# A change to a kernel

A Trainium2 kernel in raw Bass. Each change is traced through the code before it is run; then its result is given, and at the end why.

## The inputs

From the reference program:

~~~python
D_MODEL = 1024
BATCH = 1
SEQ = 256
DEPTH = 1
RET_HEADS = 4
RET_QK_DIM = 128
RET_V_DIM = 256
RET_CHUNK = 128
RET_QK_W = RET_HEADS * RET_QK_DIM
RET_V_W = RET_HEADS * RET_V_DIM
NA_HEADS = 8
NA_HEAD_DIM = 64
NA_W = NA_HEADS * NA_HEAD_DIM
GRID_W = 64
NA_WIN_ROWS = 8
NA_WIN_COLS = 16
NA_Q_BLOCK_COLS = 16
NA_K_BLOCK_COLS = 32
NA_REL_ROWS = 2 * NA_WIN_ROWS - 1
NA_REL_COLS = 2 * NA_WIN_COLS - 1
D_FF = 2816
RMS_EPS = 1e-6
ROPE_BASE = 10000.0
NEG_INF = -1e30
MIX_SPLITS = (RET_QK_W, RET_QK_W, RET_V_W, RET_V_W, NA_W, NA_W, NA_W, D_MODEL, D_MODEL)
MIX_IN_W = sum(MIX_SPLITS)
DEPTH_2 = 2
N_MIXERS = 2
N_A = (DEPTH_2 + 1) // 2
N_B = DEPTH_2 // 2
WIDTH = 3 * D_MODEL // 2
LRU_HEADS = 12
LRU_BLOCK = WIDTH // LRU_HEADS
CONV_A = 4
CONV_B = 3
LRU_C = 8.0
NORM_EPS = 1e-6
_drawn_inputs = setup_inputs
def setup_inputs(seed=0):
    out = dict(first_inputs(seed))
    for name, value in second_inputs(seed + 1).items():
        if name != "x":
            out[name + "_2"] = value
    return out
def setup_inputs(seed=0):
    import zlib
    import numpy as np
    out = dict(_drawn_inputs(seed))
    spreads = {}
    factors = {'na_rel_bias': 8.0,
     'ffn2_post_norm': 3.031,
     'norm_g_2': 3.491,
     'a_conv_b_2': 3.123,
     'a_gate_b_2': 8.0,
     'final_g_2': 2.836}
    for name, (base, spread) in spreads.items():
        noise = np.random.default_rng([zlib.crc32(name.encode()), seed]).standard_normal(out[name].shape)
        drawn = base * np.exp(spread * noise) if base else spread * noise
        out[name] = __import__('jax').numpy.asarray(drawn.astype(out[name].dtype))
    for name, factor in factors.items():
        out[name] = (out[name] * factor).astype(out[name].dtype)
    return out
~~~

## The kernel

This version passes the check below. Parts that the changes do not touch are left out, as marked.

~~~python
from contextlib import ExitStack
import numpy as np
import concourse.bass as bass
from concourse import mybir
F32 = mybir.dt.float32
F32R = mybir.dt.float32r
ALU = mybir.AluOpType
ACT = mybir.ActivationFunctionType
P = 128
S = 256
T = S // P
DM = 1024
KD = DM // P
FF = 2816
W2 = 1536
CH = W2 // P
RH, RQ, RV = 4, 128, 256
NH, ND = 8, 64
GW, GR = 64, S // 64
# ... lines 20 to 28 left out
BIG = 1e30
UNIT = 512
GROUP = 4 * UNIT
RING = 6
STAGES = [("f1_in", 22), ("f1_out", 11), ("mix_in", 26), ("na_out", 2), ("ret_out", 4), ("mix_out", 4),
          ("f2_in", 22), ("f2_out", 11), ("a_in", 12), ("a_out", 6), ("b_in", 24), ("b_out", 6)]
NG = sum(n for _, n in STAGES)
# ... lines 36 to 42 stand in the diff
    FIRST_ACC[_name] = sum(len(v) for k, v in ACC_READERS.items() if k in FIRST_ACC)
FILL_COUNTS = [("t1", 4), ("rk", 2), ("rs", 4), ("rp", 4),
               ("merged", 4), ("t2", 4), ("t3", 4),
               ("a_in", 4), ("t4", 4)]
FIRST_FILL = {name: sum(n for _, n in FILL_COUNTS[:i]) for i, (name, _) in enumerate(FILL_COUNTS)}
SPLIT_COUNTS = [("t1", 4), ("merged", 4), ("t2", 4), ("t3", 4), ("gate", 6), ("t4", 4)]
FIRST_SPLIT = {name: sum(n for _, n in SPLIT_COUNTS[:i]) for i, (name, _) in enumerate(SPLIT_COUNTS)}
WARM = 4
TILES = 11
TILES_BEFORE = {"f1_in": 0, "f2_in": TILES}
# ... lines 53 to 65 stand in the diff
            if _name == "ret_out":
                RELEASE.append(("ret", T))
            else:
                RELEASE.append(("acc", FIRST_ACC[_name] + (_g // 2 if _name.endswith("_in") else 0) + 1))
        else:
            RELEASE.append(("used", 1 + sum(kind == "used" for kind, _ in RELEASE)))
NORMS = [(0, False, 0.0, None), (1, True, 0.5, "f1_out"), (2, True, 1.0, "mix_out"), (3, True, 0.5, "f2_out"),
         (4, False, 1.0, "a_out"), (5, False, 1.0, "b_out")]
NEXT_GROUP = [FIRST_GROUP[name] for name in ("f1_in", "mix_in", "f2_in", "a_in", "b_in")] + [NG]
class Chain:
    def __init__(self, engine, semaphore):
        self.engine, self.semaphore, self.base, self.n = engine, semaphore, 0, 0
# ... lines 78 to 81 left out
def build(nc, first_in, weights, x_turned_in, x_in, gain0_in, gains, rot_in, colmask_in, dist_in, decay_in, lam_in, bias_in, gate_w_in,
          gate_b_in, conv_a_in, conv_ab_in, conv_b_in, out):
    with ExitStack() as ctx:
        base = nc.sbuf_base + (-nc.sbuf_base) % 32
        cursor = [base]
        def at(name, shape, dt, offset):
            return nc.alloc_sbuf_tensor_at(name, shape, dt, offset=offset)
# ... lines 89 to 94 left out
        def sem(name):
            return ctx.enter_context(nc.semaphore(name))
# ... lines 97 to 102 left out
        gains_at = cursor[0]
# ... lines 104 to 133 left out
        area = cursor[0] + (base - cursor[0]) % 1024
        temp_at = nc.sbuf_usable_end - 4 * T * DM - 64
        temp_at = temp_at() if callable(temp_at) else temp_at
# ... lines 137 to 174 left out
        dist = at("dist", [P, 2, T, S], F32, temp_at + 4096)
        bias_raw = at("bias_raw", [P, 2, GR, KB], F32, area + 61440)
        bias_m = at("bias_m", [P, 2, GR, KB], F32, area + 62464)
        neg_s = at("neg_s", [P, 2, P], F32, area + 63488)
        prob = at("prob", [P, 2, P], F32, temp_at)
        probT = at("probT", [P, 2, P], F32, temp_at + 1024)
        u = at("u", [P, CH, S], F32, area)
        ri = at("ri", [P, CH, 2, S], F32, area + 12288)
# ... lines 183 to 191 stand in the diff
        squares = at("squares", [P, 2, DM // 2], F32, area + 28672)
        b_gate = at("b_gate", [P, T, 256], F32, area)
        b_prod = at("b_prod", [P, 2, 2, T, P], F32, area + 2048)
        b_conv = at("b_conv", [P, S], F32, area + 6144)
        b_turned = at("b_turned", [P, 2, 4, T, QUADS, 32], F32, area + 32768)
        b_moved = at("b_moved", [P, 2, 4, T, QUADS, 32], F32, area + 40960)
        b_y = at("b_y", [P, 2, S], F32, area + 7168)
        acc = ctx.enter_context(nc.psum_tensor("acc", [P, T, 2, UNIT], F32))
        aux = ctx.enter_context(nc.psum_tensor("aux", [P, 4, UNIT], F32))
        landed = [sem(f"landed{i}") for i in range(RING)]
# ... lines 202 to 207 left out
        acc_full = [sem(f"acc_full{t}") for t in range(T)]
        acc_free_act = [sem(f"acc_free_act{t}") for t in range(T)]
        acc_free_dve = [sem(f"acc_free_dve{t}") for t in range(T)]
# ... lines 211 to 233 left out
        xn_ready = sem("xn_ready")
# ... lines 235 to 268 left out
        merged_ready = sem("merged_ready")
        gate_w_in_s = sem("gate_w_in_s")
        conv_head = sem("conv_head")
        g_full = sem("g_full")
        g_taken = sem("g_taken")
        iu_ready = sem("iu_ready")
# ... lines 275 to 281 stand in the diff
        yg_ready = sem("yg_ready")
        b_tile_turned = sem("b_tile_turned")
        b_lot_moved = [sem(f"b_lot_moved{i}") for i in range(3)]
        b_y_hi = sem("b_y_hi")
        b_y_lo = sem("b_y_lo")
        b_y_ready = sem("b_y_ready")
# ... lines 288 to 296 left out
        def wait_acc_free(pe, t, n):
            a = ACC_ORDER[:n].count("A")
            v = n - a
            if a:
                pe.wait_ge(acc_free_act[t], a)
            if v:
                pe.wait_ge(acc_free_dve[t], v)
# ... lines 304 to 310 stand in the diff
            def load_turned(j):
                sp.dma_start(x_turned[:, j].rearrange("p k q -> p (k q)"), x_turned_in[j]).then_inc(turned_landed[j], 16)
            def spread_nv():
                for t in range(T):
                    sp.wait_ge(acc_free_act[t], ACC_ORDER[:FIRST_ACC["mix_in"] + 1].count("A"))
                for b in range(NB):
                    for r in range(GR):
                        first = r % 2 * GW + KEY0[b]
                        sp.dma_start(nv_b[b][r * KB:(r + 1) * KB, :], nv[first:first + KB, r // 2, :])\
                            .then_inc(nv_spread, 16)
            load_turned(0)
            for j in range(2):
                sp.dma_start(raw[:, 0, j * UNIT:(j + 1) * UNIT], first_in[j]).then_inc(unit_landed[j], 16)
# ... lines 324 to 328 left out
            for g in range(1, 3):
                for half, done in enumerate((part_landed[g - 1], landed[g])):
                    part = slice(half * GROUP // 2, (half + 1) * GROUP // 2)
                    sp.dma_start(raw[:, g, part], weights[g - 1][:, part]).then_inc(done, 16)
            sp.dma_start(raw[:, 3, :], weights[2]).then_inc(landed[3], 16)
            for t in range(T):
                sp.dma_start(x[:, t], x_in[t * P:(t + 1) * P, :]).then_inc(x_landed[t], 16)
            for g in range(4, RING):
                sp.dma_start(raw[:, g, :], weights[g - 1]).then_inc(landed[g], 16)
            for g in range(RING, NG):
                kind, n = RELEASE[g - RING]
                sp.wait_ge({"used": group_used, "acc": acc_full[1], "acc0": acc_full[0], "ret": ret_acc_full, "pair": pair_full}[kind], n)
# ... lines 341 to 346 stand in the diff
                        for q in range(QUADS):
                            sp.dma_start(yr_moved[32 * q:32 * q + 32, :, 0, i, :], yr_turned[32 * i:32 * i + 32, :, 0, q, :])\
                                .then_inc(yr_landed[0], 16)
            for h in range(2):
                sp.wait_ge(xn_ready, 2 * 2 * 5 + h + 1)
                part = slice(h * DM // 2, (h + 1) * DM // 2)
                sp.dma_start(out[0:P, part], tmp[:, 0, part]).then_inc(stored, 16)
            sp.wait_ge(last_out_dve, 1)
            sp.dma_start(out[P:2 * P, DM // 2:], tmp[:, 1, DM // 2:]).then_inc(stored, 16)
            sp.wait_ge(stored, 16 * 2 * T)
        @block.gpsimd
        def _(pool):
# ... lines 359 to 367 left out
            def load_gains(n, post, pre):
                if post is not None:
                    pool.dma_start(gain_post[:], gains[post:post + 1, :].partition_broadcast(P)).then_inc(gains_in, 16)
                pool.dma_start(gain_pre[:], gains[pre:pre + 1, :].partition_broadcast(P)).then_inc(gains_in, 16)
            pool.wait_ge(landed[3], 16)
            for dst, src in ((colmask, colmask_in), (conv_a, conv_a_in), (conv_ab, conv_ab_in),
                             (conv_b, conv_b_in), (gate_b, gate_b_in), (rot, rot_in)):
                pool.dma_start(dst[:], src).then_inc(consts_in, 16)
# ... lines 376 to 409 left out
            def mask_bias(s):
# ... lines 411 to 415 left out
                g.tensor_tensor(bias_m[:, s % 2], bias_raw[:, s % 2],
                                colmask[:, KINDS[s % NB]].unsqueeze(1).to_broadcast([P, GR, KB]), ALU.add).then_inc(bias_ready, 1)
# ... lines 418 to 421 left out
            for n in range(2 * T):
                t = n % T
                pool.wait_ge(acc_free_dve[t], ACC_ORDER[:FIRST_ACC["mix_in"] + (2, 5)[n // T]].count("V"))
                g.tensor_tensor(stage[:, t], stage[:, t], rot_b[:, t], ALU.add).then_inc(rot_done, 1)
# ... lines 426 to 433 left out
            load_gains(2, 3, 4)
            pool.wait_ge(yr_tiles_turned, 2)
            for i in range(QUADS):
                for q in range(QUADS):
                    pool.dma_start(yr_moved[32 * q:32 * q + 32, :, 1, i, :], yr_turned[32 * i:32 * i + 32, :, 1, q, :])\
                        .then_inc(yr_landed[1], 16)
            pool.wait_ge(xn_ready, 12)
            load_gains(3, 5, 6)
# ... lines 442 to 455 stand in the diff
                buf = first // 2 % 2
                chunks = slice(first % 2 * 2, first % 2 * 2 + 2 * tiles)
                pool.wait_ge(b_tile_turned, first + tiles)
                if first >= 4 and first % 2 == 0:
                    pool.wait_ge(b_y_ready, first - 2)
                for i in range(QUADS):
                    for q in range(QUADS):
# ... lines 463 to 466 left out
        def _(act):
# ... lines 468 to 470 left out
            def round_group(g):
                act.wait_ge(landed[g % RING], 16 * (g // RING + 1))
                a.activation(w_hi[:, g % RING], raw[:, g % RING], ACT.Copy).then_inc(hi_done, 1)
# ... lines 474 to 481 left out
            def norm(n, post, factor, stage_name):
                def root(t, which):
                    c = which * 2 + t
                    scale = rstd0[:, t:t + 1] if n == 1 and which == 0 else 1.0
# ... lines 486 to 489 left out
                def first(t):
                    if post:
                        act.wait_ge(acc_full[t], FIRST_ACC[stage_name] + 1)
                        root(t, 0)
                def second(t):
                    if post:
                        act.wait_ge(x_ready, 2 * (n - 1) + t + 1)
                    else:
                        act.wait_ge(acc_free_dve[t], ACC_ORDER[:FIRST_ACC[stage_name] + 1].count("V"))
# ... lines 499 to 520 left out
            def opening():
# ... lines 522 to 533 left out
                def round_unit(j):
                    act.wait_ge(unit_landed[j], 16)
                    part = slice(j * UNIT, (j + 1) * UNIT)
                    a.activation(w_hi[:, 0, part], raw[:, 0, part], ACT.Copy).then_inc(unit_hi, 1)
                def round_half(g, half):
                    part = slice(half * GROUP // 2, (half + 1) * GROUP // 2)
# ... lines 540 to 561 left out
            def swiglu(which, normed):
                st = f"{which}_in"
                g0, c0, before = FIRST_GROUP[st], FIRST_ACC[st], TILES_BEFORE[st]
                prods0 = ACC_ORDER[:c0].count("V")
                def silu(j, par, t):
                    act.wait_ge(acc_full[t], c0 + 1 + j)
                    if not (isinstance(j, int) and j == 0 and prods0 == 0):
                        act.wait_ge(acc_free_dve[t], prods0 + j)
# ... lines 570 to 615 left out
            g0, c0 = FIRST_GROUP["mix_in"], FIRST_ACC["mix_in"]
# ... lines 617 to 640 left out
            for c in range(13):
                for t in range(T):
# ... lines 643 to 646 left out
                    act.wait_ge(acc_full[t], c0 + c + 1)
                    if c == 0:
                        act_frees(t, a.activation(nv[:, t], source, ACT.Copy))
                    elif c in (2, 3):
                        for half in range(2):
                            a.activation(nqk_part[:, t, half], acc[:, t, half, S:2 * S], ACT.Copy,
                                         scale=ND ** -0.5 if c == 3 else 1.0).then_inc(nqk_copied, 1)
                    elif c in (5, 6):
                        a.activation(rv_hi[:, t, (c - 5) * 512:(c - 4) * 512], source, ACT.Copy).then_inc(rv_hi_done, 1)
# ... lines 656 to 658 left out
                    elif c >= 9:
                        dst, col = (m_ret, c - 9) if c < 11 else (m_na, c - 11)
# ... lines 661 to 670 left out
                    if 13 <= slot < 13 + RH:
                        h = slot - 13
                        act.wait_ge(bank_free, FIRST_FILL["rs"] + h + 1)
                        a.activation(decay_hi[h][:], decay[:, h], ACT.Copy).then_inc(decay_hi_done, 1)
# ... lines 675 to 680 left out
            for t in range(T):
                act.wait_ge(yr_landed[t], 16 * MOVES)
                a.activation(yretT_hi[:, :, t * P:(t + 1) * P], yr_moved[:, :, t].rearrange("p c i b -> p c (i b)"),
                             ACT.Copy).then_inc(yr_hi, 1)
# ... lines 685 to 695 left out
            g0, c0, f0 = FIRST_GROUP["a_in"], FIRST_ACC["a_in"], FIRST_FILL["a_in"]
            def conv_start(f):
                if f < A_STRAIGHT:
                    act.wait_ge(bank_full, f0 + f + 1)
                else:
                    act.wait_ge(pair_full, f - A_STRAIGHT + 1)
                source = aux[:, f % 2] if f < A_STRAIGHT else pair_bank(f - A_STRAIGHT)
                for k in range(2):
                    ch = 2 * f + k
                    a.activation(u[:, ch], source[:, k * S:(k + 1) * S], ACT.Identity,
                                 bias=conv_ab[:, ch:ch + 1], scale=conv_a[:, ch, 3:4]).then_inc(conv_head, 1)
            def gates_of(ch):
                act.wait_ge(g_full, ch + 1)
                for k in range(2):
                    i = a.activation(ri[:, ch, k], aux[:, 2 + ch % 2, k * S:(k + 1) * S],
                                     ACT.Tanh if k else ACT.Sigmoid, bias=gate_b[:, ch, k:k + 1],
                                     scale=0.5 if k else 1.0)
                    if k == 1:
                        i.then_inc(g_taken, 1)
            def exp_tanh(ch):
                act.wait_ge(g_taken, ch + 1)
                a.activation(av[:, ch], ri[:, ch, 0], ACT.Exp, scale=lrate[:, ch:ch + 1]).then_inc(et_ready, 1)
# ... lines 718 to 724 stand in the diff
                a.activation(ri[:, 4 * m:4 * m + 4, 0], ri[:, 4 * m:4 * m + 4, 0], ACT.Sqrt,
                             bias=zero[:], scale=-1.0).then_inc(mult_ready, 1)
# ... lines 727 to 735 stand in the diff
            round_to(g0 + 5)
            stage_columns(1, 0)
            round_to(g0 + 6)
            stage_columns(0, 1)
            conv_start(0)
            conv_start(1)
            round_to(g0 + 7)
# ... lines 743 to 750 left out
            gates_of(2)
            gates_of(3)
            round_to(g0 + 10)
            conv_start(5)
            gates_of(4)
            gates_of(5)
# ... lines 757 to 786 stand in the diff
            round_to(FIRST_GROUP["b_in"] + 1)
            load_sqrt()
            norm(*NORMS[4])
            g0, c0 = FIRST_GROUP["b_in"], FIRST_ACC["b_in"]
            prods0 = ACC_ORDER[:c0].count("V")
            def b_gates(j, par, t):
                act.wait_ge(acc_full[t], c0 + 1 + j)
                act.wait_ge(acc_free_dve[t], prods0 + j)
                a.activation(b_gate[:, t, 0:P], acc[:, t, par, 2 * P:3 * P], ACT.Silu).then_inc(gate_ready[t], 1)
                a.activation(b_gate[:, t, P:2 * P], acc[:, t, par, 3 * P:4 * P], ACT.Copy).then_inc(gate_ready[t], 1)
            def b_hi(j):
                act.wait_ge(b_y_ready, 1 + j)
                a.activation(yT_hi[:, j, :], b_y[:, j % 2], ACT.Copy).then_inc(b_y_hi, 1)
# ... lines 800 to 819 left out
            def final_norm():
                act.wait_ge(acc_free_dve[0], ACC_ORDER[:FIRST_ACC["b_out"] + 1].count("V"))
                step(a.activation(tmp[:, 0], x[:, 0], ACT.Square, accum_out=sumsq[:, 2:3]))
                a.activation(std[:, 2:3], sumsq[:, 2:3], ACT.Sqrt, bias=eps1[:], scale=1.0 / DM).then_inc(pre_std, 1)
# ... lines 824 to 839 left out
        def _(dve):
# ... lines 841 to 847 left out
            def low_to(n):
                while split[0] < min(n, NG):
                    low_group(split[0], split[0] % RING)
                    split[0] += 1
            def low_half(g, half):
                assert split[0] == g
                slot, part = g % RING, slice(half * GROUP // 2, (half + 1) * GROUP // 2)
# ... lines 855 to 872 left out
            def norm(n, post, factor, stage_name):
                posts = {1: 0, 2: 1, 3: 2}
                after = NEXT_GROUP[n]
                for t in range(T):
# ... lines 877 to 879 left out
                    if post:
# ... lines 881 to 886 left out
                        i.then_inc(acc_free_dve[t], 1)
                        dve.wait_ge(acc_free_dve[t], ACC_ORDER[:FIRST_ACC[stage_name] + 1].count("V"))
                        v.scalar_tensor_tensor(x[:, t], tmp[:, t], factor, x[:, t], ALU.mult, ALU.add)\
                            .then_inc(x_ready, 1)
                    else:
                        dve.wait_ge(acc_full[t], FIRST_ACC[stage_name] + 1)
                        v.tensor_tensor(x[:, t], acc[:, t].rearrange("p h n -> p (h n)"), x[:, t], ALU.add)\
                            .then_inc(acc_free_dve[t], 1)
# ... lines 895 to 898 left out
                    for h in range(2):
                        part = slice(h * 512, (h + 1) * 512)
# ... lines 901 to 910 left out
            def opening():
# ... lines 912 to 921 left out
                def low_unit(j):
                    dve.wait_ge(unit_hi, j + 1)
                    part = slice(j * UNIT, (j + 1) * UNIT)
# ... lines 925 to 1030 left out
            g0, c0 = FIRST_GROUP["mix_in"], FIRST_ACC["mix_in"]
# ... lines 1032 to 1048 left out
            for c in range(13):
                for t in range(T):
# ... lines 1051 to 1078 left out
                    if c == 2:
                        if t == 0:
                            dve.wait_ge(pad_set, 2)
                        for half in range(2):
# ... lines 1083 to 1085 left out
                            for e in range(2):
                                rows = slice(64 * e, 64 * e + 64)
# ... lines 1088 to 1099 left out
                    if c in (5, 6):
                        part = slice((c - 5) * 512, (c - 4) * 512)
# ... lines 1102 to 1104 left out
                    if c in (7, 8):
                        dve.wait_ge(gate_ready[t], GATES_MIX + c - 6)
                        part = y_ret[:, t, (c - 7) * 512:(c - 6) * 512]
# ... lines 1108 to 1116 left out
                    if slot in (10, 11):
                        if t == 0:
                            dve.wait_ge(rq_landed, 16 * MOVES)
# ... lines 1120 to 1148 left out
                    if 0 <= s - 2 < UNITS and (s - 2) % NB == NB - 1:
                        p = (s - 2) // NB
                        dve.wait_ge(y_hi, p + 1)
                        for e in range(2):
                            rows, cols = slice(64 * e, 64 * e + 64), slice(e * S, (e + 1) * S)
# ... lines 1154 to 1156 left out
                    if 18 <= slot < 22:
                        h = slot - 18
                        dve.wait_ge(ret_sq, h + 1)
                        for tt in range(T):
                            part = y_ret[:, tt, h * RV:(h + 1) * RV]
# ... lines 1162 to 1165 left out
                    if slot == 22:
                        dve.wait_ge(ret_std_s, 1)
                        step(v.reciprocal(ret_rstd[:], ret_std[:]))
                        for tt in range(T):
                            for h in range(RH):
                                part = y_ret[:, tt, h * RV:(h + 1) * RV]
# ... lines 1172 to 1174 left out
            for t in range(T):
                dve.wait_ge(yr_hi, t + 1)
                cols = slice(t * P, (t + 1) * P)
                v.tensor_tensor(yretT_lo[:, :, cols], yr_moved[:, :, t].rearrange("p c i b -> p c (i b)"),
                                yretT_hi[:, :, cols].bitcast(F32), ALU.subtract).then_inc(yr_lo, 1)
            low_to(FIRST_GROUP["ret_out"] + 4)
            for t in range(T):
                dve.wait_ge(acc_full[t], FIRST_ACC["na_out"] + 1)
                dve.wait_ge(acc_free_act[t], ACC_ORDER[:FIRST_ACC["na_out"]].count("A"))
                v.scalar_tensor_tensor(m_na[:, t], m_na[:, t], 1.0, acc[:, t].rearrange("p h n -> p (h n)"),
                                       ALU.add, ALU.mult).then_inc(acc_free_dve[t], 1)
            for t in range(T):
                dve.wait_ge(acc_free_dve[t], ACC_ORDER[:FIRST_ACC["na_out"] + 1].count("V"))
# ... lines 1188 to 1190 left out
                for h in range(2):
                    part = slice(h * 512, (h + 1) * 512)
# ... lines 1193 to 1200 left out
                for h in range(2):
                    cols, chunks = slice(t * P, (t + 1) * P), slice(4 * h, 4 * h + 4)
                    take_lo("merged", 2 * t + h, xT_lo[:, chunks, cols], xT_hi[:, chunks, cols], heads_of(2 * t + h),
                            scale=0.5)
# ... lines 1205 to 1207 left out
            g0, c0, f0 = FIRST_GROUP["a_in"], FIRST_ACC["a_in"], FIRST_FILL["a_in"]
            def conv_rest(f):
                dve.wait_ge(conv_head, 2 * f + 2)
                source = aux[:, f % 2] if f < A_STRAIGHT else pair_bank(f - A_STRAIGHT)
                for lag in (1, 2, 3):
                    for k in range(2):
                        ch = 2 * f + k
# ... lines 1215 to 1218 left out
                i.then_inc(bank_free if f < A_STRAIGHT else pair_taken, 1)
            def with_rate(m):
# ... lines 1221 to 1223 left out
                v.scalar_tensor_tensor(ri[:, four, 1], av[:, four], 1.0, ri[:, four, 1], ALU.add, ALU.mult)\
                    .then_inc(q_ready, 1)
            def scans(m):
                four = slice(4 * m, 4 * m + 4)
                dve.wait_ge(mult_ready, m + 1)
                dve.wait_ge(q_ready, m + 1)
                step(v.scalar_tensor_tensor(ri[:, four, 1], ri[:, four, 1], 0.5, ri[:, four, 0], ALU.mult, ALU.mult))
# ... lines 1231 to 1249 stand in the diff
                dve.wait_ge(landed[g % RING], 16 * (g // RING + 1))
                v.tensor_copy(w_hi[:, g % RING], raw[:, g % RING]).then_inc(hi_done, 1)
                low_to(g + 1)
            a_out = FIRST_GROUP["a_out"]
            low_to(g0 + 6)
            conv_rest(0)
            conv_rest(1)
            low_to(g0 + 8)
            conv_rest(2)
            conv_rest(3)
            conv_rest(4)
# ... lines 1261 to 1293 stand in the diff
            low_to(FIRST_GROUP["b_in"] + 1)
            norm(*NORMS[4])
            g0, prods0 = FIRST_GROUP["b_in"], ACC_ORDER[:FIRST_ACC["b_in"]].count("V")
            gate0 = GATES_F2 + TILES
            def b_products(j, par, t):
                dve.wait_ge(gate_ready[t], j * 2 + (gate0 + 2))
                v.tensor_tensor(b_prod[:, par, :, t], acc[:, t, par, 0:2 * P].rearrange("p (c n) -> p c n", c=2),
                                b_gate[:, t].rearrange("p (c n) -> p c n", c=2), ALU.mult).then_inc(acc_free_dve[t], 1)
            def b_turn(j):
                p = j // 2
                for t in range(T):
                    dve.wait_ge(acc_free_dve[t], prods0 + 1 + j)
                if p >= 2 and j % 2 == 0:
                    dve.wait_ge(b_lot_moved[(p - 2) % 3], 16 * MOVES * ((p - 2) // 3 + 1))
# ... lines 1308 to 1311 left out
            def b_short_conv(j):
                lot = j // 2 + (j == CH - 1)
                dve.wait_ge(b_lot_moved[lot % 3], 16 * MOVES * (lot // 3 + 1))
# ... lines 1315 to 1321 left out
            def b_lo(j):
                dve.wait_ge(b_y_hi, 1 + j)
                v.tensor_tensor(yT_lo[:, j, :], b_y[:, j % 2], yT_hi[:, j, :].bitcast(F32), ALU.subtract).then_inc(b_y_lo, 1)
# ... lines 1325 to 1351 left out
            def final_norm():
                b_out = FIRST_ACC["b_out"]
                dve.wait_ge(gains_in, 128)
                dve.wait_ge(acc_full[0], b_out + 1)
                v.tensor_tensor(x[:, 0], acc[:, 0].rearrange("p h n -> p (h n)"), x[:, 0], ALU.add)\
                    .then_inc(acc_free_dve[0], 1)
                dve.wait_ge(pre_std, 2 * 5 + 1)
                step(v.reciprocal(rstd[:, 2:3], std[:, 2:3]))
                for h in range(2):
                    part = slice(h * DM // 2, (h + 1) * DM // 2)
                    v.scalar_tensor_tensor(tmp[:, 0, part], x[:, 0, part], rstd[:, 2:3], gain_pre[:, part],
                                           ALU.mult, ALU.mult).then_inc(xn_ready, 1)
                for h in range(2):
                    part = slice(h * DM // 2, (h + 1) * DM // 2)
                    if h == 0:
                        dve.wait_ge(half_full, 1)
                    else:
                        dve.wait_ge(acc_full[1], b_out + 1)
                    v.tensor_tensor(x[:, 1, part], acc[:, 1, h], x[:, 1, part], ALU.add).then_inc(x_half_ready, 1)
# ... lines 1371 to 1385 left out
        def _(pe):
# ... lines 1387 to 1448 left out
            def column_tile(g, par, t, before_half=None):
                for half in range(2):
                    if before_half:
                        before_half(half)
                    if t == 0:
                        pe.wait_ge(lo_done, g + (half + 1))
                    for unit in range(4):
                        i = product(acc[:, t, par], xT_hi, xT_lo, 4 * half + unit, t, (g + half) % RING, unit,
                                    half == 0 and unit == 0, half == 1 and unit == 3)
                    if t == 1 and half == 0:
                        i.then_inc(group_used, 1)
                i.then_inc(acc_full[t], 1)
# ... lines 1461 to 1486 left out
            def norm_transposes(n):
                def run(t):
                    for h in range(2):
                        pe.wait_ge(xn_ready, 4 * n + 2 * t + h + 1)
                        if FIRST_FILL[f"t{n}"]:
                            pe.wait_ge(bank_free, FIRST_FILL[f"t{n}"])
                        for c in range(4):
                            i = m.transpose(aux[:, 2 * t + h, c * P:(c + 1) * P],
                                            tmp[:, t, (4 * h + c) * P:(4 * h + c + 1) * P], ident[:])
                        i.then_inc(bank_full, 1)
                return run
            def out_stage(st, hi, lo, chunks, wait_chunk=lambda n: None, after_first=lambda: None, norm=None,
                          last=3, free=lambda t: None):
                groups = chunks // 2
                blocks = [(0, 1)] + [(n,) for n in range(2, groups - last)] + [tuple(range(groups - last, groups))]
                for block in blocks:
                    for t in range(T):
                        if block[0] == 0:
                            wait_acc_free(pe, t, FIRST_ACC[st])
                            free(t)
                        if st == "b_out" and t == 1 and block[-1] == groups - 1:
                            last_by_halves(st, block, hi, lo, chunks)
                            continue
                        for n in block:
                            if t == 0:
                                wait_chunk(n)
                            end = norm if t == 1 and n == groups - 1 else None
                            out_tile(st, n, t, hi, lo, chunks, acc_target, lambda t: (acc_full[t], 1),
                                     (lambda: norm_transposes(norm)(0)) if end else None)
                    if block[0] == 0:
                        after_first()
            def first_columns(n, st, in_last=None):
                run = norm_transposes(n)
# ... lines 1520 to 1543 left out
            g0, c0 = FIRST_GROUP["mix_in"], FIRST_ACC["mix_in"]
# ... lines 1545 to 1549 left out
            def pair_group(c, t):
                g = g0 + 2 * c + t
                pe.wait_ge(lo_done, g + 1)
                for half in range(2):
                    dst = acc[:, t, half]
# ... lines 1555 to 1586 left out
            def extras(slot):
# ... lines 1588 to 1591 left out
                if 12 <= slot < 16:
                    h = slot - 12
                    pe.wait_ge(bank_free, FIRST_FILL["rs"] + h)
                    if h == 0:
                        pe.wait_ge(rq_landed, 16 * MOVES)
# ... lines 1597 to 1600 left out
                if 18 <= slot < 22:
                    h = slot - 18
                    pe.wait_ge(bank_free, FIRST_FILL["rp"] + h)
                    if h == 0:
                        for t in range(T):
                            pe.wait_ge(acc_free_dve[t], ACC_ORDER[:c0 + 7].count("V"))
                    pe.wait_ge(decay_lo_done, h + 1)
                    cols = slice(h * RV, (h + 1) * RV)
                    for t in range(T):
                        dst, q = aux[:, 0, t * RV:(t + 1) * RV], slice(t * P, (t + 1) * P)
# ... lines 1611 to 1623 left out
            for c in (2, 3):
                for t in range(T):
                    wait_acc_free(pe, t, c0 + c)
                    pair_group(c, t)
                    extras(2 * c + t)
            for c in range(4, 13):
                for t in range(T):
                    wait_acc_free(pe, t, c0 + max(c - 1, 4))
                    column_tile(g0 + 2 * c, c % 2, t)
                    extras(2 * c + t)
            for t in range(T):
                wait_acc_free(pe, t, FIRST_ACC["na_out"])
# ... lines 1636 to 1655 left out
            for t in range(T):
                wait_acc_free(pe, t, FIRST_ACC["mix_out"])
# ... lines 1658 to 1664 left out
            g0, c0, f0 = FIRST_GROUP["a_in"], FIRST_ACC["a_in"], FIRST_FILL["a_in"]
            n_act = ACC_ORDER[:c0].count("A")
            def staged_transposes(c):
                for t in range(T):
                    pe.wait_ge(acc_free_act[t], n_act + c + 1)
# ... lines 1670 to 1677 left out
            def lru_gates(ch):
                if ch < 8:
                    pe.wait_ge(bank_free, f0 + ch // 2 + 1)
                else:
                    pe.wait_ge(pair_taken, ch // 2 - 3)
                if ch >= 2:
                    pe.wait_ge(g_taken, ch - 1)
                if ch == 0:
                    pe.wait_ge(gate_w_in_s, 16)
                for k in range(2):
                    i = m.matmul(aux[:, 2 + ch % 2, k * S:(k + 1) * S], gate_w[:, ch, k], u[:, ch], start=True, stop=True)
                i.then_inc(g_full, 1)
            def pair_product(b, half):
# ... lines 1691 to 1700 stand in the diff
                    m.matmul(dst, w_hi[:, slot, w], xT_hi[:, k, :], start=k == 0, stop=False)
                    m.matmul(dst, w_hi[:, slot, w], xT_lo[:, k, :], start=False, stop=False)
                    i = m.matmul(dst, w_lo[:, slot, w], xT_hi[:, k, :], start=False, stop=k == KD - 1)
                if half:
                    i.then_inc(pair_full, 1)
            first_columns(3, "a_in", lambda half: staged_transposes(0) if half else None)
            for b in range(A_PAIRS):
# ... lines 1708 to 1721 stand in the diff
            for j in range(2, CH):
                for t in range(T):
                    pe.wait_ge(acc_free_dve[t], n_dve + j - 1)
                    column_tile(g0 + 2 * j, j % 2, t)
            out_stage("b_out", yT_hi, yT_lo, CH, lambda n: pe.wait_ge(b_y_lo, 2 * n + 2))
def _stream(inputs):
    def columns(w, order):
        w = w.reshape(KD, P, -1)[:, :, order]
        w = w.reshape(2, 4, P, order.shape[0], UNIT).transpose(3, 0, 2, 1, 4)
        return w.reshape(-1, P, GROUP)
# ... lines 1732 to 1734 left out
    def rows(w):
        return w.reshape(-1, 2, P, DM).transpose(0, 2, 1, 3).reshape(-1, P, GROUP)
    def blocks(parts, width, at):
        each = at[1] // width
        return np.array([[p * at[1] + b * width + i for p in parts for i in range(width)] for b in range(each)])
    ff = blocks((0, 1), 256, (0, FF))
    mix_starts = {"rq": 0, "rk": 512, "rv": 1024, "rg": 2048, "nq": 3072, "nk": 3584, "nv": 4096,
                  "gr": 4608, "gn": 5632}
    mix = np.array([np.arange(mix_starts[n] + 512 * c, mix_starts[n] + 512 * (c + 1))
                    for n, c in (("nv", 0), ("rq", 0), ("rk", 0), ("rv", 0), ("rv", 1),
# ... lines 1745 to 1751 stand in the diff
        columns(a["ffn1_w_in"][0], ff), rows(a["ffn1_w_out"][0]), columns(a["w_mix_in"][0], mix[:2]),
# ... lines 1753 to 1758 stand in the diff
    padded = np.pad(rows, ((0, 0), (0, 0), (GW - 1 - REL_C // 2, GW - 1 - REL_C // 2)))
    p, b, e, r, c, key_r, key_c = np.ix_(range(NH // 2), range(NB), range(2), range(GR), range(QB), range(GR), range(KB))
    windows = padded[2 * p + e, key_r - r + GR - 1, np.array(KEY0)[b] + key_c - (b * QB + c) + GW - 1]
    return windows.reshape(UNITS, P, GR, KB)
def _by_chunk(v):
    v = np.asarray(v)
    return np.moveaxis(v.reshape(v.shape[:-1] + (CH, P)), (-1, -2), (0, 1))
# ... lines 1766 to 1811 left out
~~~

## The check

Each version is built for the chip and then run in the instruction-level simulator with its race detector on. The run must end, and the outputs must be finite and agree with the reference within bounds. A version can fail by a data race, a semaphore race, a deadlock, NaN or inf, wrong values, a read of memory that it has not written, or a refusal by the build. The simulator fills memory that was never written with NaN and refuses most reads of bytes that still belong to an earlier tile.

## Change 1, to the kernel above

~~~diff
--- before.py
+++ after.py
@@ -36,7 +36,7 @@
 FIRST_GROUP = {name: sum(n for _, n in STAGES[:i]) for i, (name, _) in enumerate(STAGES)}
 GROUPS = dict(STAGES)
 ACC_READERS = {"f1_in": "V" * 11, "f1_out": "V", "mix_in": "AVVVVVVVVAAAA", "na_out": "V", "mix_out": "V",
-               "f2_in": "V" * 11, "f2_out": "V", "a_in": "AA", "a_out": "V", "b_in": "V" * 12, "b_out": "V"}
+               "f2_in": "V" * 11, "f2_out": "V", "a_in": "AAVVV", "a_out": "V", "b_in": "V" * 12, "b_out": "V"}
 ACC_ORDER = "".join(ACC_READERS.values())
 FIRST_ACC = {}
 for _name in ACC_READERS:
@@ -53,13 +53,15 @@
 TURNS = (TILES + 1) // 2
 QUADS = P // 32
 MOVES = QUADS * QUADS
-A_STRAIGHT, A_PAIRS = 4, 8
+A_STRAIGHT, A_PAIRS, A_GATES = 4, 2, 3
 B_LOTS = [(0, 2), (2, 2), (4, 2), (6, 2), (8, 2), (10, 1), (11, 1)]
 RELEASE = []
 for _name, _n in STAGES:
     for _g in range(_n):
-        if _name == "a_in" and _g >= A_STRAIGHT:
+        if _name == "a_in" and A_STRAIGHT <= _g < A_STRAIGHT + A_PAIRS:
             RELEASE.append(("pair", _g - A_STRAIGHT + 1))
+        elif _name == "a_in" and _g > A_STRAIGHT + A_PAIRS and _g % 2:
+            RELEASE.append(("acc", FIRST_ACC[_name] + (_g - A_PAIRS) // 2 + 1))
         elif _name == "mix_in" and _g in (4, 6):
             RELEASE.append(("acc0", FIRST_ACC[_name] + _g // 2 + 1))
         elif _name.endswith("_in") and _g % 2 or _name.endswith("_out") and _g == _n - 1:
@@ -183,9 +185,9 @@
         av = at("av", [P, CH, S], F32, area + 36864)
         gate_w = at("gate_w", [P, CH, 2, P], F32, area + 51200)
         a_stage = [at("a_stage0", [P, T, 512], F32, area + 63488), at("a_stage1", [P, T, 512], F32, temp_at)]
-        yg_0 = at("yg_0", [P, 4, 512], F32, temp_at)
-        yg_4 = at("yg_4", [P, 2, 512], F32, area + 63488)
-        yg = [yg_0[:, n] for n in range(4)] + [yg_4[:, n] for n in range(2)]
+        yg_turned = [at(f"yg_turned{b}", [P, QUADS, 4, T, 32], F32, gains_at + 4096 * b) for b in range(2)]
+        yg = [at(f"yg{j}", [P, QUADS, 4, T, 32], F32, place)
+              for j, place in enumerate((temp_at, temp_at + 4096, area + 63488))]
         yT_hi = at("yT_hi", [P, CH, S], F32R, area + 51200)
         yT_lo = at("yT_lo", [P, CH, S], F32R, area + 12288)
         x_scaled = at("x_scaled", [P, 2, DM // 2], F32, area + 24576)
@@ -275,7 +277,9 @@
         et_ready = sem("et_ready")
         pair_full = sem("pair_full")
         pair_taken = sem("pair_taken")
-        gate_tanh_ready = sem("gate_tanh_ready")
+        yg_landed = [sem(f"yg_landed{j}") for j in range(A_GATES)]
+        yg_rest_landed = [sem(f"yg_rest_landed{j}") for j in range(1, A_GATES)]
+        silu_ready = sem("silu_ready")
         q_ready = sem("q_ready")
         y_low = sem("y_low")
         mult_ready = sem("mult_ready")
@@ -304,7 +308,18 @@
         def act_frees(t, instruction):
             instruction.then_inc(acc_free_act[t], 1)
         def pair_bank(b):
-            return acc[:, b % 4 // 2, b % 2]
+            return acc[:, b // 2, b % 2]
+        def yg_moves(j, rows):
+            for i in rows:
+                for q in range(QUADS):
+                    yield (yg[j][32 * q:32 * q + 32, i].rearrange("p c t b -> p (c t b)"),
+                           yg_turned[j % 2][32 * i:32 * i + 32, q].rearrange("p c t b -> p (c t b)"))
+        def gate_turned(j):
+            return ACC_ORDER[:FIRST_ACC["a_in"] + A_STRAIGHT // 2 + j + 1].count("V")
+        def yg_part(n):
+            return yg[n // 2][:, :, n % 2 * 2:n % 2 * 2 + 2].rearrange("p i c t b -> p (c t) i b")
+        def in_quads(part):
+            return part.rearrange("p c (t i b) -> p (c t) i b", t=T, b=32)
         block = ctx.enter_context(nc.Block())
         @block.sync
         def _(sp):
@@ -341,6 +356,12 @@
                 sp.dma_start(raw[:, g % RING, :], weights[g - 1]).then_inc(landed[g % RING], 16)
                 if g - RING == FIRST_GROUP["mix_in"] + 1:
                     spread_nv()
+                for j in range(A_GATES):
+                    if g - RING == FIRST_GROUP["a_in"] + A_STRAIGHT + A_PAIRS + 2 * j + 1:
+                        for t in range(T):
+                            sp.wait_ge(acc_free_dve[t], gate_turned(j))
+                        for dst, src in yg_moves(j, range(QUADS // 2 if j else QUADS)):
+                            sp.dma_start(dst, src).then_inc(yg_landed[j], 16)
                 if g - RING == FIRST_GROUP["mix_in"] + 22:
                     sp.wait_ge(yr_tiles_turned, 1)
                     for i in range(QUADS):
@@ -442,14 +463,20 @@
             move_tiles(TILES)
             pool.wait_ge(x_ready, 2 * 2 + 1)
             pool.dma_start(gate_w[:], gate_w_in).then_inc(gate_w_in_s, 16)
-            pool.wait_ge(xn_ready, 16)
-            load_gains(4, None, 7)
             def input_gates(chunks):
                 for ch in chunks:
                     pool.wait_ge(g_taken, ch + 1)
                     step(g.tensor_tensor(ri[:, ch, 1], ri[:, ch, 1], u[:, ch], ALU.mult))
                     g.tensor_tensor(ri[:, ch, 1], ri[:, ch, 1], u[:, ch], ALU.add).then_inc(iu_ready, 1)
             input_gates(range(CH))
+            for j in range(1, A_GATES):
+                for t in range(T):
+                    pool.wait_ge(acc_free_dve[t], gate_turned(j))
+                for dst, src in yg_moves(j, range(QUADS // 2, QUADS)):
+                    pool.dma_start(dst, src).then_inc(yg_rest_landed[j - 1], 16)
+            pool.wait_ge(yg_landed[1], 8 * MOVES)
+            pool.wait_ge(yg_rest_landed[0], 8 * MOVES)
+            load_gains(4, None, 7)
             pool.wait_ge(xn_ready, 20)
             load_gains(5, None, 8)
             for n, (first, tiles) in enumerate(B_LOTS):
@@ -718,7 +745,7 @@
                 a.activation(ri[:, ch, 0], ri[:, ch, 0], ACT.Tanh, scale=lrate_half[:, ch:ch + 1]).then_inc(et_ready, 1)
             def gated_hi(n):
                 act.wait_ge(yg_ready, n + 1)
-                a.activation(yT_hi[:, 2 * n:2 * n + 2, :], yg[n].rearrange("p (c q) -> p c q", c=2), ACT.Copy)\
+                a.activation(in_quads(yT_hi[:, 2 * n:2 * n + 2, :]), yg_part(n), ACT.Copy)\
                     .then_inc(bank_hi, 1)
             def root(m):
                 act.wait_ge(et_ready, 8 * (m + 1))
@@ -727,9 +754,12 @@
             def stage_columns(c, t):
                 act.wait_ge(acc_full[t], c0 + c + 1)
                 act_frees(t, a.activation(a_stage[c][:, t], acc[:, t, c], ACT.Copy))
-            def gate_tanh(p):
-                act.wait_ge(pair_full, p + 3)
-                a.activation(yg[p], pair_bank(p + 2), ACT.Tanh, scale=0.5).then_inc(gate_tanh_ready, 1)
+            def silu_gate(j):
+                act.wait_ge(yg_landed[j], (8 if j else 16) * MOVES)
+                if j:
+                    act.wait_ge(yg_rest_landed[j - 1], 8 * MOVES)
+                tile = yg[j].rearrange("p i c t b -> p (i c t b)")
+                a.activation(tile, tile, ACT.Silu).then_inc(silu_ready, 1)
             a_out = FIRST_GROUP["a_out"]
             round_to(g0 + 4)
             stage_columns(0, 0)
@@ -757,30 +787,25 @@
             round_to(g0 + 11)
             gates_of(6)
             gates_of(7)
-            gate_tanh(0)
             gates_of(8)
             gates_of(9)
             round_to(g0 + 12)
             gates_of(10)
             gates_of(11)
-            for ch in range(4):
+            for ch in range(CH):
                 exp_tanh(ch)
-            gate_tanh(1)
-            for ch in range(4, CH):
-                exp_tanh(ch)
-            gate_tanh(2)
             for four in range(3):
                 root(four)
-            gate_tanh(3)
+            silu_gate(0)
             gated_hi(0)
             gated_hi(1)
-            gate_tanh(4)
             split[0] += 2
             round_to(a_out + 3)
-            gate_tanh(5)
+            silu_gate(1)
             gated_hi(2)
             gated_hi(3)
             round_to(a_out + 4)
+            silu_gate(2)
             gated_hi(4)
             gated_hi(5)
             round_to(a_out + 6)
@@ -1231,19 +1256,21 @@
                 for ch in range(4 * m, 4 * m + 4):
                     i = v.tensor_tensor_scan(u[:, ch], av[:, ch], ri[:, ch, 1], 0.0, ALU.mult, ALU.add)
                 step(i)
-            def gate_product(p):
-                dve.wait_ge(gate_tanh_ready, p + 1)
-                v.scalar_tensor_tensor(yg[p], yg[p], 1.0, pair_bank(p + 2), ALU.add, ALU.mult)\
-                    .then_inc(pair_taken, 1)
+            def turn_gate(j, t):
+                dve.wait_ge(acc_full[t], c0 + A_STRAIGHT // 2 + j + 1)
+                if j >= 2:
+                    dve.wait_ge(yg_landed[j - 2], 16 * MOVES)
+                v.transpose(yg_turned[j % 2][:, :, :, t].rearrange("p q c b -> p c q b"),
+                            acc[:, t, j % 2].rearrange("p (c q b) -> p c q b", c=4, b=32))\
+                    .then_inc(acc_free_dve[t], 1)
             def gated(n):
-                dve.wait_ge(pair_taken, n + 3)
-                v.scalar_tensor_tensor(yg[n], yg[n], 0.5,
-                                       u[:, 2 * n:2 * n + 2].rearrange("p c q -> p (c q)"), ALU.mult, ALU.mult)\
+                dve.wait_ge(silu_ready, n // 2 + 1)
+                v.tensor_tensor(yg_part(n), yg_part(n), in_quads(u[:, 2 * n:2 * n + 2]), ALU.mult)\
                     .then_inc(yg_ready, 1)
             def gated_lo(n):
                 dve.wait_ge(bank_hi, FIRST_SPLIT["gate"] + n + 1)
-                v.tensor_tensor(yT_lo[:, 2 * n:2 * n + 2].rearrange("p c q -> p (c q)"), yg[n],
-                                yT_hi[:, 2 * n:2 * n + 2].rearrange("p c q -> p (c q)").bitcast(F32), ALU.subtract)\
+                v.tensor_tensor(in_quads(yT_lo[:, 2 * n:2 * n + 2]), yg_part(n),
+                                in_quads(yT_hi[:, 2 * n:2 * n + 2].bitcast(F32)), ALU.subtract)\
                     .then_inc(y_low, 1)
             def both_parts(g):
                 assert split[0] == g
@@ -1261,33 +1288,33 @@
             low_to(g0 + 9)
             conv_rest(5)
             low_to(g0 + 10)
-            gate_product(0)
+            turn_gate(0, 0)
             low_to(g0 + 12)
+            turn_gate(0, 1)
             both_parts(a_out)
             with_rate(0)
-            gate_product(1)
+            turn_gate(1, 0)
             with_rate(1)
             both_parts(a_out + 1)
             with_rate(2)
-            gate_product(2)
+            turn_gate(1, 1)
             scans(0)
             gated(0)
             gated(1)
-            gate_product(3)
+            turn_gate(2, 0)
             gated_lo(0)
+            gated_lo(1)
             scans(1)
-            gated_lo(1)
-            gate_product(4)
+            turn_gate(2, 1)
             gated(2)
             gated(3)
-            gate_product(5)
-            scans(2)
+            low_to(a_out + 3)
             gated_lo(2)
             gated_lo(3)
-            low_to(a_out + 3)
+            scans(2)
+            low_to(a_out + 4)
             gated(4)
             gated(5)
-            low_to(a_out + 4)
             gated_lo(4)
             gated_lo(5)
             low_to(a_out + 6)
@@ -1691,10 +1718,7 @@
                 g = g0 + A_STRAIGHT + b
                 if half == 0:
                     pe.wait_ge(lo_done, g + 1)
-                    if b < 4:
-                        pe.wait_ge(acc_free_act[b // 2], n_act + 1 + b % 2)
-                    else:
-                        pe.wait_ge(pair_taken, b - 3)
+                    pe.wait_ge(acc_free_act[b // 2], n_act + 1 + b % 2)
                 dst, slot = pair_bank(b)[:, half * S:(half + 1) * S], g % RING
                 for k in range(KD):
                     w = slice(2 * P * k + P * half, 2 * P * k + P * (half + 1))
@@ -1708,14 +1732,25 @@
                 for half in range(2):
                     if (b, half) == (1, 0):
                         staged_transposes(1)
-                    first = {(1, 0): 0, (1, 1): 2, (2, 0): 4, (2, 1): 6, (3, 0): 8, (3, 1): 10}.get((b, half))
-                    if first is not None:
-                        lru_gates(first)
-                        lru_gates(first + 1)
+                    if b:
+                        lru_gates(2 * half)
+                        lru_gates(2 * half + 1)
                     pair_product(b, half)
+            gates0, n_gates = g0 + A_STRAIGHT + A_PAIRS, ACC_ORDER[:c0 + A_STRAIGHT // 2].count("V")
+            def gates_at(first):
+                def run(half):
+                    lru_gates(first + 2 * half)
+                    lru_gates(first + 2 * half + 1)
+                return run
+            for j in range(A_GATES):
+                for t in range(T):
+                    if j < 2 and t == 0:
+                        pe.wait_ge(pair_taken, j + 1)
+                    elif j >= 2:
+                        pe.wait_ge(acc_free_dve[t], n_gates + j - 1)
+                    column_tile(gates0 + 2 * j, j % 2, t, None if j else gates_at(4 * t + 4))
             pe.wait_ge(g_taken, CH)
-            out_stage("a_out", yT_hi, yT_lo, CH, lambda n: pe.wait_ge(y_low, n + 1), lambda: None, 4,
-                      free=lambda t: pe.wait_ge(pair_taken, 6 + 2 * t))
+            out_stage("a_out", yT_hi, yT_lo, CH, lambda n: pe.wait_ge(y_low, n + 1), lambda: None, 4)
             g0 = FIRST_GROUP["b_in"]
             n_dve = ACC_ORDER[:FIRST_ACC["b_in"]].count("V")
             first_columns(4, "b_in")
@@ -1745,7 +1780,8 @@
                                  ("rg", 0), ("rg", 1), ("gr", 0), ("gr", 1), ("gn", 0), ("gn", 1))])
     nqk = np.arange(mix_starts["nq"], mix_starts["nv"]).reshape(4, 2 * P)
     a_cols = np.array([np.arange(W2 + 512 * c, W2 + 512 * (c + 1)) for c in range(2)])
-    a_pairs = np.concatenate([np.arange(W2 + 1024, 2 * W2), np.arange(W2)]).reshape(A_PAIRS, 2 * P)
+    a_pairs = np.arange(W2 + 1024, 2 * W2).reshape(A_PAIRS, 2 * P)
+    a_gates = np.arange(W2).reshape(A_GATES, UNIT)
     b_cols = blocks((0, 1, 3, 2), P, (0, W2))
     a = {k: np.asarray(v) for k, v in inputs.items()}
     return np.concatenate([
@@ -1753,6 +1789,7 @@
         pairs(a["w_mix_in"][0], nqk), columns(a["w_mix_in"][0], mix[2:]),
         rows(a["w_na_out"][0]), rows(a["w_ret_out"][0]), rows(a["w_mix_out"][0]),
         columns(a["ffn2_w_in"][0], ff), rows(a["ffn2_w_out"][0]), columns(a["a_w_in_2"][0], a_cols), pairs(a["a_w_in_2"][0], a_pairs),
+        columns(a["a_w_in_2"][0], a_gates),
         rows(a["a_w_out_2"][0]), columns(a["b_w_in_2"][0], b_cols), rows(a["b_w_out_2"][0])])
 def _bias_windows(rel):
     rows = rel[:, REL_R // 2 - (GR - 1):REL_R // 2 + GR]
~~~

### Trace

1. Hunks in order.
 - `ACC_READERS["a_in"]` goes from "AA" to "AAVVV". This shifts `ACC_ORDER` from there on, and `FIRST_ACC` and the V counts for the stages after a_in.
 - `A_PAIRS` becomes 2, `A_GATES = 3` is added, and `RELEASE` gets a new arm.
 - `yg_turned[2]` sits at `gains_at`. `yg[3]` sits at `temp_at`, `temp_at+4096` and `area+63488`, 4096 bytes each.
 - Semaphores: `gate_tanh_ready` goes; `yg_landed[3]`, `yg_rest_landed[2]` and `silu_ready` come.
 - Helpers: `pair_bank`, `yg_moves`, `gate_turned`, `yg_part`, `in_quads`.
 - SP issues moves inside the weight loop. The pool issues the second halves and moves `load_gains(4)` later.
 - ACT: `silu_gate` replaces `gate_tanh`. DVE: `turn_gate` replaces `gate_product`, and the order changes.
 - PE: two pairs, then three column tiles into `acc[:, t, j % 2]`; `free=` is dropped.
 - Host: `a_pairs`, `a_gates`, one more `columns` call.

2. Stream. a_in has 4 + 2 + 3·2 = 12 groups, matching `("a_in", 12)`. `a_pairs` has 512 columns reshaped to (2, 256), and `a_gates` 1536 to (3, 512). The concatenation puts the gates after the pairs, so `gates0 = g0+6` agrees.

3. RELEASE. Groups 0..3 give used, acc c0+1, used, acc c0+2. Groups 4 and 5 give pair 1 and 2. Group 6 is even, hence used. Group 7 gives c0+(7-2)//2+1 = c0+3, group 9 c0+4, group 11 c0+5. `column_tile` raises `group_used` once per tile at t=1, half 0, so three new "used" entries meet three new increments. `acc_full[1]` reaches c0+3, c0+4, c0+5 in turn. The counts close.

4. PSUM reuse. Pairs 0 and 1 write `acc[:,0,0]` and `acc[:,0,1]` after `acc_free_act[0] >= n_act + 1 + b % 2`.
 - Tile j=0, t=0 rewrites `acc[:,0,0]`: `pair_taken >= 1` means `conv_rest(4)` is done.
 - Does t=1, which has no wait, overwrite `acc[:,1,0]` while ACT copies it? `staged_transposes(0)` and `(1)` waited `acc_free_act[t]` for both t earlier in PE order. Closed.
 - j=1, t=0 waits `pair_taken >= 2`. j=2 waits `n_gates+1`, which is `turn_gate(0, t)`.
 - a_out: `wait_acc_free` counts all three V's, so the dropped `free=` is covered.
 - Each `acc[:, t, par]` is one 2 KiB bank, so DVE on one and PE on another do not collide.

5. Layout. The input of `turn_gate` has partition 32i+r and column 128c+32q+b'. The 32x32 block transpose, which the Trainium skill's VectorE page limits to independent blocks, gives `yg_turned[32i+b', q, c, t, r]`. The move puts partition 32i+b', block q, at `yg[32q+b', i, c, t, r]`. That is channel 128c+32q+b' and token 128t+32i+r. `in_quads` splits token as (t i b), and (c t) merges on both sides (strides 32 and 128). `yg_part(n)` takes tile n//2 and chunks 2(n%2)..: chunk 4(n//2)+2(n%2) = 2n. Shapes are [P,4,4,32] on all operands, three free dims. The transpose output has strides c 64, q 256, b 1, also three. VectorE and ScalarE may read fp32 PSUM, and all outputs are in SBUF. Two tensor inputs of `gated` are both SBUF from partition 0. The move runs are 256 contiguous elements with partitions in dim 0.

6. Function. Before: 0.5(tanh(x/2)+1)x times u; now Silu(x) times u, the same value.

7. Semaphore amounts. j=0: 16 moves of 16 = 256 = 16·MOVES. j=1,2: SP 8 moves = 128 = 8·MOVES, pool the same on `yg_rest_landed[j-1]`. Every waiter takes the full total. `turn_gate(2, t)` rewrites `yg_turned[0]` after `yg_landed[0] >= 256`, the whole of j=0's reads, since j=0 has no pool half.

8. `yg_turned` against the gains. Do the overlays meet live gains? The allocation lines after `gains_at` are left out. `load_gains` writes `gain_post` only with `post`, and later calls pass None. The pool waits for both halves of j=1 before writing `gain_pre`, which fits `gain_pre` being the second 4096 bytes. DVE finished norm 3 before `turn_gate(0, 0)`, whose `acc_full` depends on that norm's `xn_ready`. The dropped `xn_ready >= 16` is implied by `gate_turned(1)`. The number of `gains_in` increments is unchanged.

9. `yg` overlays. `yg[0]` covers `a_stage1`, `yg[2]` covers `a_stage0`, `yg[0..1]` cover `tmp`. PE's transposes of these precede the gate tiles, and the tile's `acc_full` leads to DVE's turn and then the move. Norm 4 touches `tmp` only after a_out, which needed every `y_low`. Closed.

10. `yT_lo` over `ri`. `gated_lo(n)` writes 2048 bytes at `area+12288+2048n`, which is `ri[:, n]`. `gated_lo(1)` now precedes `scans(1)`. It hits channel 1, used by `scans(0)`; `scans(1)` uses 4..7. n=2,3 hit channels 2,3; n=4,5 hit 4,5 after `scans(1)`. `scans(2)` uses 8..11. `yT_hi` overlays `gate_w`, but ACT does every `exp_tanh`, after `g_taken`, before `gated_hi(0)`.

11. Deadlock, first part. PE tile 0 waits `pair_taken 1`, then `lru_gates(4..7)`. `conv_rest(2..4)` precede `turn_gate(0, 0)` on DVE. `lru_gates(7)` needs `g_taken 6`, from `gates_of(5)` after `conv_start(5)`, which needs `pair_full 2`, already raised. `low_to(g0+12)` needs `round_to(g0+12)`, after `gates_of(9)`; PE gives `lru_gates(8)`, `(9)` in t=1 half 0 without DVE's help beyond `conv_rest(4)`. `lru_gates(10)` needs `pair_taken 2`, from `conv_rest(5)`, earlier. `both_parts(a_out)` needs group 6 used, raised at t=1 half 0. Lines with `conv_start(2..4)` are left out; they are unchanged and precede these.

12. Deadlock, SP. Release index 7 belongs to the load of a_out+1; it is issued, then SP waits for `turn_gate(0)`, which DVE runs before `both_parts(a_out)`. Index 9 loads a_out+3, then waits for `turn_gate(1, 1)`; before it DVE needs only a_out+1, already issued. Index 11 loads a_out+5, then waits for `turn_gate(2, 1)`, before which DVE needs `gated(0)`, `gated(1)` (`silu_ready 1`, j=0 moves) and `scans(1)`. None needs a later load.

13. Deadlock, ACT and DVE tail. ACT: `silu_gate(0)`, `gated_hi(0)`, `(1)`, `round_to(a_out+3)`, `silu_gate(1)`, `gated_hi(2)`, `(3)`, `round_to(a_out+4)`, `silu_gate(2)`. DVE `gated(2)` waits `silu_ready 2`; ACT needs only `gated(0)`, `(1)` and group a_out+2, released by group 8's use. `low_to(a_out+3)` follows that rounding; `low_to(a_out+4)` follows `gated(3)`. `silu_gate(2)` needs j=2 moves, after `turn_gate(2, 1)`, already passed. `hi_done` keeps order, since ACT rounds a_out+2 only after `gated(1)`, itself after `both_parts(a_out+1)`. The pool's rest for j=1 is issued before it waits for j=2. No cycle.

14. Weighing. No printed line fails. Five net semaphores are added; the total cannot be formed. The riskiest access is the overlay of `yg_turned` on the gains: the reuse by `turn_gate(2)` is closed by `dve.wait_ge(yg_landed[j - 2], 16 * MOVES)` and the gain reload by the pool's two waits, given the hidden placement. The forecast is that the version passes.

Verdict before the run: it passes the check (chance of passing: 83 in 100).

### Result

The version passed the check. It also gave the right result on a Trainium2 chip.

## Why change 1 passed

A near version failed with a data race:

~~~text
RaceCondition: Single-core race (core 0)
READ(yg_turned0_139) without proper synchronization with prior op WRITE(yg_turned0_139) which is DVE instruction #498, but this READ is only synchronized with DVE instructions through #496. The current op is SDMA packets on HWDGE queue of SP (qSPDynamicHW) engines 0,1,2,3,4,5,6,7,8,9,10,11,12,13,14,15 (#158 on engine 0).
Prior Instruction I-3113 : DVE StreamTranspose wait:S[acc_full0]>=42 out=[dt.float32@yg_turned0_139_set:[[1024, 128], [64, 4], [256, 4], [1, 32]]] in=[dt.float32@acc_set:[[2048, 128], [1, 512]]]  update:S[acc_free_dve0]++1
[cut]
~~~

From that version to this one:

~~~diff
--- before.py
+++ after.py
@@ -278,5 +278,4 @@
         pair_full = sem("pair_full")
         pair_taken = sem("pair_taken")
-        yg_tiles_turned = sem("yg_tiles_turned")
         yg_landed = [sem(f"yg_landed{j}") for j in range(A_GATES)]
         yg_rest_landed = [sem(f"yg_rest_landed{j}") for j in range(1, A_GATES)]
@@ -316,4 +315,6 @@
                     yield (yg[j][32 * q:32 * q + 32, i].rearrange("p c t b -> p (c t b)"),
                            yg_turned[j % 2][32 * i:32 * i + 32, q].rearrange("p c t b -> p (c t b)"))
+        def gate_turned(j):
+            return ACC_ORDER[:FIRST_ACC["a_in"] + A_STRAIGHT // 2 + j + 1].count("V")
         def yg_part(n):
             return yg[n // 2][:, :, n % 2 * 2:n % 2 * 2 + 2].rearrange("p i c t b -> p (c t) i b")
@@ -358,5 +359,6 @@
                 for j in range(A_GATES):
                     if g - RING == FIRST_GROUP["a_in"] + A_STRAIGHT + A_PAIRS + 2 * j + 1:
-                        sp.wait_ge(yg_tiles_turned, T * (j + 1))
+                        for t in range(T):
+                            sp.wait_ge(acc_free_dve[t], gate_turned(j))
                         for dst, src in yg_moves(j, range(QUADS // 2 if j else QUADS)):
                             sp.dma_start(dst, src).then_inc(yg_landed[j], 16)
@@ -469,5 +471,6 @@
             input_gates(range(CH))
             for j in range(1, A_GATES):
-                pool.wait_ge(yg_tiles_turned, T * (j + 1))
+                for t in range(T):
+                    pool.wait_ge(acc_free_dve[t], gate_turned(j))
                 for dst, src in yg_moves(j, range(QUADS // 2, QUADS)):
                     pool.dma_start(dst, src).then_inc(yg_rest_landed[j - 1], 16)
@@ -1261,5 +1264,4 @@
                             acc[:, t, j % 2].rearrange("p (c q b) -> p c q b", c=4, b=32))\
                     .then_inc(acc_free_dve[t], 1)
-                v.nop().then_inc(yg_tiles_turned, 1)
             def gated(n):
                 dve.wait_ge(silu_ready, n // 2 + 1)
~~~

The easiest place to break is the move that reads `yg_turned` after `turn_gate` writes it. In the passing version SP and the pool run `wait_ge(acc_free_dve[t], gate_turned(j))` for both t, and that semaphore is raised by `.then_inc(acc_free_dve[t], 1)` on the transpose itself. From the code, `gate_turned` counts the V entries: 34 before a_in, so 35, 36 and 37 for j = 0, 1, 2.

The near version waited on `yg_tiles_turned`, raised by `v.nop().then_inc(yg_tiles_turned, 1)` after each transpose. The Trainium skill's PSUM page gives the deciding rule: a nop is a sequencer instruction, and its increment can fire while the engine instruction before it is still in flight. An increment on the producing instruction itself fires at its completion.

The message agrees. SP's DMA read of `yg_turned0_139` is ordered only through DVE #496, while the write is #498, a transpose with `wait:S[acc_full0]>=42`. FIRST_ACC of a_in is 39, so 42 is c0 + 3, that is `turn_gate(0, 0)`. That transpose already updated `acc_free_dve0`; the near version's moves did not wait on it. The message names SP only; the pool's moves for j = 1 and 2 waited on the same semaphore and are likely exposed too, which the message shown does not test.

The reuse by `turn_gate(2, t)` is held by `dve.wait_ge(yg_landed[j - 2], 16 * MOVES)`.

The trace in hindsight. The forecast was right. No step's conclusion is false, but step 13's "ACT needs only `gated(0)`, `(1)` and group a_out+2" leaves out the j=1 moves that `silu_gate(1)` waits for; they follow `turn_gate(1, 1)`, which DVE runs before `gated(2)`, so no cycle arises. Steps 7 and 12 decided most of it: every DMA total is waited for in full (256 for j = 0, 128 per half otherwise), and SP's waits on the turns form no cycle. The trace never tested what the near version broke: it did not compute `gate_turned(j)` or say that the increment sits on the transpose itself; step 4 ties the count only to `turn_gate(0, t)`, and step 9 only says the tile's `acc_full` "leads to DVE's turn and then the move". Steps 8 and 9 rested on left-out placements of the gains and `tmp`, and step 11 on left-out `conv_start` lines. The pass settles, for the simulator, the gains overlay and the semaphore count; the chip run gave the right result separately.

To carry over. When a DMA is made to read what a VectorE instruction has just written, check that the semaphore it waits on shows that instruction complete, as an increment on the instruction itself does and one on a nop after it, with no wait or drain in between, does not; and recount the awaited value for each trip.
